# A change to a kernel

A Trainium2 kernel in Tile. Each change is traced through the code before it is run; then its result is given, and at the end why.

## The inputs

From the reference program:

~~~python
D_MODEL = 1024
BATCH = 1
SEQ = 512
DEPTH = 2
CTX_LEN = 256
GRID_W = 64
N_MOD = 6
RMS_EPS = 1e-6
NEG_INF = -1e30
D_POOL = D_MODEL // 2
POOL_WINDOWS = (2, 4, 8, 16)
D_POOL_GROUP = D_POOL // len(POOL_WINDOWS)
NA_HEAD_DIM = 64
D_NA = D_MODEL - D_POOL
NA_HEADS = D_NA // NA_HEAD_DIM
WIN_R = 8
WIN_C = 16
D_IN_EVEN = D_POOL + 3 * D_NA
RW_HEAD = 64
RW_HEADS = D_MODEL // RW_HEAD
DECAY_LORA = 64
AAA_LORA = 64
GATE_LORA = 128
GN_EPS = 64e-5
D_FF = 4 * D_MODEL
DEPTH_2 = 1
MLA_HEADS = 8
MLA_NOPE = 64
MLA_ROPE = 32
MLA_V = 64
MLA_Q_LORA = 512
MLA_KV_LORA = 256
DIL_HEADS = 8
DIL_HEAD_DIM = 64
DIL_PATTERNS = ((128, 1), (512, 4), (2048, 16))
DIL_WIDTH = DIL_HEADS * DIL_HEAD_DIM
MIX_WIDTH = MLA_HEADS * MLA_V + DIL_WIDTH
IN_COLS = MLA_Q_LORA + MLA_KV_LORA + MLA_ROPE + 3 * DIL_WIDTH
D_FF_2 = 2816
CONV_WIDTH = 3
ROPE_THETA = 10000.0
EPS = 1e-6
Q_BLOCK = 128
NEG_INF_2 = -1e30
_drawn_inputs = setup_inputs
def setup_inputs(seed=0):
    out = dict(first_inputs(seed))
    for name, value in second_inputs(seed + 1).items():
        if name != "x":
            out[name + "_2"] = value
    return out
def setup_inputs(seed=0):
    import zlib
    import numpy as np
    out = dict(_drawn_inputs(seed))
    spreads = {}
    factors = {'ev_rpb': 8.0,
     'rw_w1': 8.0,
     'rw_w2': 8.0,
     'rw_a0': 4.463,
     'rw_a1': 5.624,
     'rw_a2': 5.61,
     'rw_kk': 3.672,
     'rw_lnb': 8.0,
     'b_ada_2': 3.474,
     'g_mix_norm_2': 8.0,
     'g_q_lat_2': 8.0,
     'g_kv_lat_2': 8.0,
     'g_mla_q_nope_2': 8.0,
     'g_mla_q_pe_2': 8.0,
     'g_mla_k_nope_2': 8.0,
     'g_mla_k_pe_2': 8.0,
     'g_dil_q_2': 8.0,
     'g_dil_k_2': 8.0,
     'g_ffn_norm_2': 4.488,
     'b_conv_2': 8.0}
    for name, (base, spread) in spreads.items():
        noise = np.random.default_rng([zlib.crc32(name.encode()), seed]).standard_normal(out[name].shape)
        drawn = base * np.exp(spread * noise) if base else spread * noise
        out[name] = jnp.asarray(drawn.astype(out[name].dtype))
    for name, factor in factors.items():
        out[name] = (out[name] * factor).astype(out[name].dtype)
    return out
~~~

## The kernel

This version passes the check below. Parts that the changes do not touch are left out, as marked.

~~~python
import itertools
import math
from contextlib import ExitStack
import numpy as np
import concourse.bass as bass
import concourse.tile as tile
from concourse import mybir
F32 = mybir.dt.float32
F32R = mybir.dt.float32r
BF16 = mybir.dt.bfloat16
I32 = mybir.dt.int32
AF = mybir.ActivationFunctionType
ALU = mybir.AluOpType
AX = mybir.AxisListType
PSUM = bass.MemoryType.PSUM
DRAM = bass.MemoryType.DRAM
NX, NC_, D = 512, 256, 1024
NT = NX + NC_
NEG = -1e30
WSTART = (0, 8, 24, 32)
CH = 64
# ... lines 22 to 29 left out
def _colv(v):
    return np.ascontiguousarray(np.asarray(v, np.float32).reshape(-1, 128).T)
COLS = {}
def _cols_layout():
    names = [
# ... lines 35 to 41 stand in the diff
    o = 0
    for n, k in names:
        COLS[n] = (o, k)
        o += k
    return o
NCOLS = _cols_layout()
CST = {}
def _consts():
    parts = {}
# ... lines 51 to 69 left out
    parts["mdil"] = np.where(n > 0, np.log(np.maximum(n, 1)), NEG)
    s = np.arange(64)
    strict = (s[:, None] < s[None, :]).astype(float)
# ... lines 73 to 79 stand in the diff
    d32 = np.power(f32(10000.0), (f32(-2.0) * np.arange(16, dtype=f32) / f32(32)).astype(f32)).astype(f32)
    parts["invf"] = np.broadcast_to(np.concatenate([d64, d32]), (128, 48))
    o = 0
    cols = []
    for k, v in parts.items():
# ... lines 85 to 90 left out
def _na_index():
    idx = np.full((4, 128, 256), 15 * 31)
    for b in range(4):
        for r in range(8):
            for cl in range(16):
                c = 16 * b + cl
                cs = min(max(c - 8, 0), 48)
# ... lines 98 to 103 left out
def prep(inp):
# ... lines 105 to 108 left out
    cols = np.zeros((128, NCOLS), np.float32)
    def put(name, arr):
        o, n = COLS[name]
        assert arr.shape == (128, n), (name, arr.shape)
        cols[:, o:o + n] = arr
    put("c", _colv(g["c"]))
    put("cc", _colv(g["c_ctx"]))
    put("c2", _colv(g["c_2"]))
    put("adab0", _colv(g["ada_b"][0]))
    put("adab1", _colv(g["ada_b"][1]))
    put("adab2", _colv(g["b_ada_2"][0]))
# ... lines 120 to 132 stand in the diff
    put("gql", _colv(g["g_q_lat_2"]))
    put("gkl", _colv(g["g_kv_lat_2"]))
    one = np.ones(64, np.float32)
    put("gq", np.concatenate([g["g_mla_q_nope_2"][0], one])[:, None])
    put("gk", np.concatenate([g["g_mla_k_nope_2"][0], one])[:, None])
# ... lines 138 to 149 left out
    for i in range(2):
        a[f"w1_{i}"] = _units(g["mlp_w1"][i], 8, 256)
        w2 = g["mlp_w2"][i].reshape(8, 4, 128, 2, 512).transpose(0, 3, 2, 1, 4)
        a[f"w2_{i}"] = np.ascontiguousarray(w2).reshape(16, 128, 2048)
    rpb = g["ev_rpb"][0].reshape(8, 465)
    rpb = np.concatenate([rpb, np.full((8, 1), NEG, np.float32)], 1)
    a["nab"] = np.ascontiguousarray(rpb[:, _na_index()].transpose(1, 2, 0, 3)).reshape(4, 128, 8 * 256)
    for n in ("wr", "wk", "wv", "wo"):
# ... lines 158 to 169 stand in the diff
    a["wkpe"] = _units(win[:, 768:800], 8, 32)
    a["wqb"] = _units(g["w_q_b_2"][0], 4, 384)
    wkv = g["w_kv_b_2"][0].reshape(256, 8, 128)
    a["wkb"] = _units(np.ascontiguousarray(wkv[:, :, :64]).reshape(256, 512), 2, 512)
    a["wvb"] = _units(np.ascontiguousarray(wkv[:, :, 64:]).reshape(256, 512), 2, 512)
# ... lines 175 to 185 left out
            self.t[g] = [pool.tile([128, kb, n], F32R, name=f"{tag}_{g}{p}", tag=f"{tag}_{g}{p}") for p in ("hi", "lo")]
# ... lines 187 to 189 left out
        return [self.t[g[0]][p][:, k, g[3] % NX:g[3] % NX + g[2]] for p in (0, 1)]
class Scan:
    def __init__(self, prog):
# ... lines 193 to 219 stand in the diff
        self.side[q] = side
        return q
    def const(self, name):
        o, n = CST[name]
        t = self.cp.tile([128, n], F32, name="c_" + name)
        self.nc.sync.dma_start(t, self.p.i["cst"][:, o:o + n])
# ... lines 226 to 236 stand in the diff
    def interleave(self, work, steps, first=0):
        for k, i in enumerate(work):
            g = steps[first + k * (len(steps) - first) // len(work)]
            self.p.tc.add_manual_dep(i, g.name, mybir.DependencyInfo(mybir.DependencyClass.NoSync, mybir.DependencyReason.DATA), reason="interleave")
    def drop(self, q):
        q.release()
        self.pools.remove(q)
    def release(self, side):
        for q in [q for q in reversed(self.pools) if self.side[q] == side]:
            self.drop(q)
# ... lines 247 to 350 stand in the diff
            t = tmp[:, :(31 - s) * s].rearrange("p (a b) -> p a b", b=s)
# ... lines 352 to 358 stand in the diff
        for q in range(4):
# ... lines 360 to 448 stand in the diff
        nc.vector.tensor_scalar(v, Y[:, :8], 64e-5, None, ALU.add)
# ... lines 450 to 462 stand in the diff
        nc.vector.tensor_tensor(y, y, g, ALU.mult)
        nc.sync.dma_start(self.p.zd[rows, :], y)
class Prog:
    def __init__(self, tc, ins, out, dbg=None, stages=(0, 1, 2)):
        self.tc, self.nc, self.i, self.out, self.dbg = tc, tc.nc, ins, out, dbg
        self.stages = stages
        self.side = None
    def tap(self, name, ap):
        if self.dbg is not None and name in self.dbg:
            self.nc.sync.dma_start(self.dbg[name], ap)
    def col(self, name, j=0, n=1):
        o, k = COLS[name]
        return self.cols[:, o + j:o + j + n]
    def cst(self, name):
        o, n = CST[name]
        return self.cstt[:, o:o + n]
    def pt(self, tag, shape=(128, 512)):
        return self.psp[tag].tile(list(shape), F32, name=tag, tag=tag)
    def wload(self, src, n, queue=None):
# ... lines 482 to 484 left out
    def wsplit(self, src, n=2048, eng=None):
        nc = self.nc
        raw = self.wload(src, n)
        hi = self.wsp.tile([128, 2048], F32R, name="wh", tag="wh")
        lo = self.wsp.tile([128, 2048], F32R, name="wl", tag="wl")
        nc.scalar.copy(hi[:, :n], raw[:, :n])
        (eng or nc.vector).tensor_tensor(lo[:, :n], raw[:, :n], hi[:, :n], ALU.subtract)
        return hi, lo
    def mm3(self, out, lhs, rhs, first=True, last=True):
        mm = self.nc.tensor.matmul
        mm(out, lhs[0], rhs[0], start=first, stop=False)
        mm(out, lhs[0], rhs[1], start=False, stop=False)
        return mm(out, lhs[1], rhs[0], start=False, stop=last)
# ... lines 498 to 518 left out
        rb = rb or self.tmp.tile([128, 4, 128], F32, name="rb", tag="t")
# ... lines 520 to 523 left out
            nc.tensor.matmul(bc[:, tt * 128:(tt + 1) * 128], rb[:, tt, :], self.cst("ident"), start=True, stop=True)
# ... lines 525 to 534 left out
        ps = self.pt(f"s{g}")
# ... lines 536 to 539 left out
                nc.tensor.matmul(ps[:, :256], self.cst("one").to_broadcast([128, 128]), sq, start=i == 0, stop=i == len(blocks) - 1)
# ... lines 541 to 555 left out
            nc.tensor.transpose(ps[:, 256 + tt * 128:384 + tt * 128], acc[:, tt * 128:(tt + 1) * 128], self.cst("ident"))
# ... lines 557 to 560 left out
        return self.bcast(r, 256, ps, rb=self.gt(g).rearrange("p (t k) -> p t k", t=2))
    def modulate(self, blocks, g, bc, acol, scol, hi, lo, f32=None):
# ... lines 563 to 620 left out
        ps = self.pt(self.adatag)
        for v in range(nv):
            for m in range(2):
                nc.tensor.transpose(ps[:, (m * nv + v) * 128:(m * nv + v + 1) * 128], acc[v][:, m * 128:(m + 1) * 128], self.cst("ident"))
# ... lines 625 to 654 left out
        sums = {}
# ... lines 656 to 673 left out
    def run(self):
        tc, nc = self.tc, self.nc
        with ExitStack() as ctx:
            E = ctx.enter_context
            self.const = E(tc.tile_pool(name="const", bufs=1))
# ... lines 679 to 684 left out
            self.cols = c.tile([128, NCOLS], F32, name="cols")
            nc.sync.dma_start(self.cols, self.i["cols"])
            n = sum(CST["inve"])
            self.cstt = c.tile([128, n], F32, name="cst")
# ... lines 689 to 700 left out
        self.xp = self.tc.alloc_tile_pool(name=self.uniq("xp"), bufs=1, side="right")
# ... lines 702 to 708 left out
    def psum_swap(self, old, **bufs):
        for t in reversed(old):
            self.psp.pop(t).release()
        for t, b in bufs.items():
            self.psp[t] = self.tc.alloc_tile_pool(name="ps_" + t, bufs=b, space=PSUM)
# ... lines 714 to 787 left out
        def products():
            for u, g in [(u, g) for u in range(2) for g in groups] + self.pair_order(2, fine):
                _, v, n, o = g
                if u not in w:
                    w[u] = self.wsplit(self.i[wname][u])
                for m in range(2):
                    ps = self.pt("mm")
                    for k in range(8):
                        s = slice(k * 256 + m * 128, k * 256 + (m + 1) * 128)
                        self.mm3(ps[:, :n], (w[u][0][:, s], w[u][1][:, s]), cat(k, g), k == 0, k == 7)
                    nc.scalar.copy(y[:, u * 2 + m, o:o + n], ps[:, :n])
                if u == 3:
                    yield g
# ... lines 801 to 883 left out
    def even_mixer(self, act, ap, kv, h):
        tc, nc = self.tc, self.nc
        vd = self.dram.tile([NX, 512], F32, name="v_rows")
# ... lines 887 to 910 left out
        self.side = self.ada_vec("ada0", "adab0", self.vecs01(), range(8, 20), self.mod[0])
        with ExitStack() as ctx:
            E = ctx.enter_context
# ... lines 914 to 999 left out
        ps = self.pt("st")
        nc.tensor.matmul(ps[:, :n], poolw[:, gi * 128:(gi + 1) * 128], t[:, :n], start=True, stop=True)
        nc.scalar.activation(po[:, gi, o:o + n], ps[:, :n], AF.Copy, scale=self.col("psc", gi))
    def attend(self, p2, qt, b, qP, kT, vd, vctx, chi, clo):
        nc = self.nc
        O = self.pt("st")
# ... lines 1006 to 1049 left out
        else:
            dst = lambda t: t[:, :, :NX].rearrange("p k (r b c) -> p k r b c", r=8, b=4)[:, :, :, b, :]
            src = O.rearrange("p (k r c) -> p k r c", k=4, r=8)
        self.split_sb(dst(chi), dst(clo), src)
    def pv(self, pool, out, es, vs):
# ... lines 1055 to 1060 left out
                nc.tensor.transpose(pt[:, i * 128:(i + 1) * 128], e[:, i * 128:(i + 1) * 128], self.cst("ident"))
# ... lines 1062 to 1064 left out
        for i in range(n):
            for hh in range(2):
                bi = nc.tensor.matmul(out[hh * 64:(hh + 1) * 64], vs[hh][i], pTs[hh][:, i * 128:(i + 1) * 128], start=i == 0, stop=i == n - 1)
        return bi
# ... lines 1069 to 1079 stand in the diff
        scan.rest()
# ... lines 1081 to 1090 stand in the diff
        for u in range(4):
            nc.sync.dma_start(w[u], self.i["wo"][u])
        scan.rest(z[:, 7, :])
# ... lines 1094 to 1098 left out
        for m in range(8):
            for n in range(2):
                ps, o = self.pt("a"), slice(n * 256, n * 256 + 256)
                for k in range(early):
                    bi = nc.tensor.matmul(ps[:, :256], wcol(m, k), z[:, k, o], start=k == 0, stop=k == early - 1)
# ... lines 1104 to 1107 left out
        self.psum(mm=4, s0=1, s1=1, s2=1, b=1)
        self.adatag = "b"
        self.xp = tc.alloc_tile_pool(name="xp", bufs=1)
# ... lines 1111 to 1123 left out
        with ExitStack() as ctx:
            E = ctx.enter_context
# ... lines 1126 to 1134 left out
    def features(self, A1, bcs, xd):
# ... lines 1136 to 1138 left out
        mp, p2, hp, xxp = pool("l1m", 1), pool("l1f", 2), pool("l1h", 1), pool("l1x", 1)
# ... lines 1140 to 1150 left out
        parts = (("c", 0, NC_), ("x", 0, 255), ("x", 255, 257))
# ... lines 1152 to 1164 left out
        lp = pool("l1l", 1)
        self.tmp = pool("tmp", 3)
        self.psum(mm=4, st=3, a=1)
# ... lines 1168 to 1178 left out
        both, xo = self.groups(), (("x", 0, NX, 0),)
# ... lines 1180 to 1186 left out
        def evac_dir(dst, ps, o, n, func):
            nc.scalar.activation(dst[0:64, o:o + n], ps[0:64, :n], func)
            nc.scalar.activation(dst[64:128, o:o + n][:, ::-1], ps[64:128, :n], func)
        def split(t, n):
            hi, lo = (lp.tile([128, NT], F32R, name=k, tag=k, bufs=2) for k in ("lr_hi", "lr_lo"))
            self.split_sb(hi[:, :n], lo[:, :n], t[:, :n])
# ... lines 1193 to 1209 stand in the diff
        def gates(t):
            hi, lo = t
            w = self.wsplit(self.i["g2w"], 1024)
# ... lines 1213 to 1220 left out
        pss = [(self.pt("mm"), self.pt("mm")) for _ in both_lora]
# ... lines 1222 to 1224 left out
        ts = []
        for (_, _, func), ps in zip(both_lora, pss):
            t = p2.tile([128, NT], F32, name="lr", tag="rev")
# ... lines 1228 to 1253 stand in the diff
                if u:
                    w = self.wsplit(self.i[wname][u])
                for ms in ((0, 1),) if u == 0 else ((0,), (1,)):
                    pss = [[self.pt("mm") for g in groups] for m in ms]
# ... lines 1258 to 1264 left out
        def evac_k(b, pss):
            t = p2.tile([128, NT], F32, name="kblk", tag="kblk")
            kk = p2.tile([128, NT], F32, name="kkblk", tag="kkblk")
            kc = self.col("kk", b)
            ss = self.pt("st")
            for i, (ps, o, n) in enumerate(((pss[0], 0, NC_), (pss[1], NC_, NX))):
                nc.scalar.copy(t[:, o:o + n], ps[:, :n])
                sq = self.tmp.tile([128, 512], F32, name="sq", tag="t")
                nc.scalar.activation(sq[:, :n], ps[:, :n], AF.Square, scale=kc)
                for tt in range(n // 128):
                    c = (o // 128 + tt) * 2
                    nc.tensor.matmul(ss[:, c:c + 2], sq[:, tt * 128:(tt + 1) * 128], self.cst("sel1"), start=True, stop=True)
            v = self.small.tile([128, 12], F32, name="kkv", tag="kkv")
            nc.vector.tensor_scalar(v, ss[:, :12], 1e-24, None, ALU.max)
            r = self.rsqrt_small(v, 12)
# ... lines 1280 to 1292 stand in the diff
        nc.sync.dma_start(flip, self.i["cst"][:, o:o + n])
        def values(first):
            w, act = first
            later = lambda: None
            for u in range(4):
                if u:
                    w = self.wsplit(self.i["wv"][u])
                cs = slice(u * 256, (u + 1) * 256)
                pairs = ((NX, 0), (0, NC_), (256, NC_ + 256))
                pss = [self.pt("mm") for _ in pairs]
# ... lines 1303 to 1314 left out
                    vt = p2.tile([128, NT], F32, name="vt", tag="kblk")[:, :512]
# ... lines 1316 to 1345 left out
        scan = Scan(self)
# ... lines 1347 to 1351 left out
    def dense(self, ps, n, w, stride, off, act, o=0):
        hi, lo = act
# ... lines 1354 to 1385 left out
        for name, o, c0, half in (("qd", 0, 0, 32), ("kd", 64, 0, 32), ("q", 128, 32, 16), ("k", 160, 32, 16)):
# ... lines 1387 to 1401 left out
        sq = t2.tile([128, 512], F32, name="sq", tag="sq")[:, :h * c].rearrange("p (h c) -> p h c", h=h)
# ... lines 1403 to 1417 left out
    def stage2(self, bcs):
# ... lines 1419 to 1421 left out
        with ExitStack() as ctx:
            E = ctx.enter_context
# ... lines 1424 to 1433 left out
            t2 = ctx1.enter_context(tc.tile_pool(name="s2t", bufs=2))
            y2 = ctx1.enter_context(tc.tile_pool(name="s2y", bufs=4))
            small, self.small = self.small, ctx1.enter_context(tc.tile_pool(name="s2small", bufs=3))
            with ExitStack() as ctx2:
                E2 = ctx2.enter_context
                h1 = E2(tc.tile_pool(name="s2h", bufs=1))
# ... lines 1440 to 1473 left out
                        nc.tensor.transpose(ps[:, tt * 32:(tt + 1) * 32], kp[:, tt * 128:(tt + 1) * 128], self.cst("ident")[0:32, 0:32])
# ... lines 1475 to 1511 left out
                    def turn(u=u, ys=ys):
                        for m in range(2):
                            ps = self.pt("t")
                            for tt in range(4):
                                nc.tensor.transpose(ps[:, tt * 128:(tt + 1) * 128], ys[tt // 2][:, tt % 2 * 256 + m * 128:tt % 2 * 256 + (m + 1) * 128],
                                                    self.cst("ident"))
                            b = (u - 3) % 2 * 2 + m
                            if u < 5:
                                nc.scalar.activation(QD[:, b], ps, AF.Copy, scale=0.125)
                            else:
                                nc.scalar.copy(KD[:, b], ps)
# ... lines 1523 to 1531 left out
                        nc.tensor.transpose(ps[0:96, tt * 128:(tt + 1) * 128], ys[tt][:, h], self.cst("ident"))
# ... lines 1533 to 1620 left out
        self.psum(mm=6, s0=1, s1=1)
# ... lines 1622 to 1699 left out
    ins = {k: nc.dram_tensor(f"in_{k}_dram", v.shape, mybir.dt.from_np(v.dtype), kind="ExternalInput").ap() for k, v in arrays.items()}
# ... lines 1701 to 1706 left out
~~~

## The check

Each version is built for the chip and then run in the instruction-level simulator with its race detector on. The run must end, and the outputs must be finite and agree with the reference within bounds. A version can fail by a data race, a semaphore race, a deadlock, NaN or inf, wrong values, a read of memory that it has not written, or a refusal by the build. The simulator fills memory that was never written with NaN and refuses most reads of bytes that still belong to an earlier tile. Tile gives a tile its slot at its first write; tiles of one tag take their slots in the order in which the code first writes them, while other ready work may be reordered; a deadlock over slots is found when the kernel is built. The race detector takes semaphore waits and drains, with what follows from them, as order. Queue order serves between TensorE's matmuls and transposes, except in the row-tile case below; on another engine it does not order a compute instruction's write after an earlier compute instruction's read, whatever the distance. It also counts as data races, when nothing orders them, two engines on one PSUM bank and 32-partition quadrant, reads included; two matmuls from different row tiles of one tiling mode into one bank and quadrant; and two Pool instructions in which different Q7 cores both read or both write the same 16 partitions, the cores being counted from each operand's start partition. A wait on an engine's compute instruction covers its earlier compute instructions. Most reads of SBUF or PSUM bytes last written under another tensor's name are refused, padding included.

## Change 1, to the kernel above

~~~diff
--- before.py
+++ after.py
@@ -35,7 +35,7 @@
         ("c", 8), ("cc", 8), ("c2", 8),
         ("adab0", 48), ("adab1", 48), ("adab2", 48),
         ("ng", 64), ("psc", 4), ("mu", 48),
-        ("w0", 16), ("a0", 16), ("kk", 8), ("ka", 16), ("rk", 16), ("lng", 8), ("lnb", 8),
+        ("w0", 16), ("a0", 16), ("kk", 8), ("ka", 8), ("rk", 8), ("lng", 8), ("lnb", 8),
         ("gmix", 8), ("gql", 4), ("gkl", 2), ("gq", 1), ("gk", 1), ("gffn", 8),
         ("conv", 132), ("bconv", 44),
     ]
@@ -73,7 +73,7 @@
     incl = (s[:, None] <= s[None, :]).astype(float)
     blk = np.concatenate([strict, incl], 1)
     parts["mscan"] = np.concatenate([blk, blk], 0)
-    parts["mdiag"] = np.tile(strict[:32, :32], (4, 1))
+    parts["bdiag"] = np.kron(np.eye(2), np.ones((64, 64)))
     parts["flip"] = np.eye(128)[::-1]
     f32 = np.float32
     d64 = np.power(f32(10000.0), (f32(-2.0) * np.arange(32, dtype=f32) / f32(64)).astype(f32)).astype(f32)
@@ -120,13 +120,11 @@
     put("ng", _colv(g["norm_g"]))
     put("psc", _colv(g["ev_pool_scale"]))
     put("mu", _colv(g["rw_mu"]))
-    dj = lambda v: np.ascontiguousarray(v.reshape(2, 16, 64).transpose(0, 2, 1).reshape(128, 16))
-    dup = lambda v: np.concatenate([v.reshape(16, 64).T] * 2, 0)
-    put("w0", dj(g["rw_w0"][0]))
-    put("a0", dj(g["rw_a0"][0]))
+    put("w0", _colv(g["rw_w0"]))
+    put("a0", _colv(g["rw_a0"]))
     put("kk", _colv(g["rw_kk"]))
-    put("ka", dup(g["rw_ka"]))
-    put("rk", dup(g["rw_rk"]))
+    put("ka", _colv(g["rw_ka"]))
+    put("rk", _colv(g["rw_rk"]))
     put("lng", _colv(g["rw_lng"]))
     put("lnb", _colv(g["rw_lnb"]))
     put("gmix", _colv(g["g_mix_norm_2"]))
@@ -158,12 +156,8 @@
         a[n] = _units(g["rw_" + n][0], 8, 256)
     lora = np.concatenate([g["rw_w1"][0, 0], g["rw_w1"][0, 1], g["rw_a1"][0, 0], g["rw_a1"][0, 1], g["rw_g1"][0]], 1)
     a["lora1"] = _units(lora, 8, 128)
-    for n, key in (("w2bd", "rw_w2"), ("a2bd", "rw_a2")):
-        bd = np.zeros((128, 16, 128), np.float32)
-        w = g[key][0].reshape(2, 64, 16, 64)
-        bd[:64, :, :64] = w[0]
-        bd[64:, :, 64:] = w[1]
-        a[n] = bd.reshape(128, 2048)
+    for n in ("w2", "a2"):
+        a["rw" + n] = np.ascontiguousarray(g["rw_" + n][0]).reshape(128, 1024)
     a["g2w"] = np.ascontiguousarray(g["rw_g2"][0])
     win = g["w_in_2"][0]
     a["win2"] = _units(np.concatenate([win[:, :768], win[:, 800:]], 1), 8, 256)
@@ -193,27 +187,27 @@
         self.p, self.nc = prog, prog.nc
         nc = self.nc
         self.pools, self.side = [], {}
-        self.cp = self.cp0 = self.pool("sc_c", 1, "right")
+        self.cp = self.pool("sc_c", 1, "right")
         self.sp = self.pool("sc_s", 1, "right")
-        self.hp, self.lp = {0: self.pool("sc_h0", 1, "right")}, {True: self.pool("sc_l0", 1, "right")}
+        self.hp = {0: self.pool("sc_h0", 1, "right")}
         self.fp = self.pool("sc_f", 1, "right")
-        self.mscan, self.mdiag = self.const("mscan"), self.const("mdiag")
+        self.mscan, self.bdiag = self.const("mscan"), self.const("bdiag")
         self.mreset = self.cp.tile([128, NT], BF16, name="mreset")
         nc.vector.memset(self.mreset, 1.0)
         nc.vector.memset(self.mreset[:, ::CH], 0.0)
-        self.P = self.cp.tile([128, 2, NT // CH, 1 + CH], F32, name="P")
-        nc.gpsimd.memset(self.P, 0.0)
-        for d in range(2):
-            nc.vector.memset(self.P[d * 64:d * 64 + 64, d, :, 0:1], 1.0)
-        self.al = self.cp.tile([128, 2, 16], F32, name="al")
-        self.be = self.cp.tile([128, 2, 16], F32, name="be")
-        ka = prog.col("ka", 0, 16)
-        for slot in range(2):
-            rb, rk = (slice(0, 64), slice(64, 128)) if slot == 0 else (slice(64, 128), slice(0, 64))
-            nc.vector.memset(self.al[rb, slot, :], -0.5)
-            nc.vector.memset(self.be[rb, slot, :], -0.5)
-            nc.vector.tensor_scalar(self.al[rk, slot, :], ka[rk], 0.5, None, ALU.mult)
-            nc.vector.tensor_scalar(self.be[rk, slot, :], ka[rk], -0.5, 1.0, ALU.mult, ALU.add)
+        self.P, self.Ld = {}, {}
+        self.fixed(0)
+        self.al = self.cp.tile([128, 8], F32, name="al")
+        self.be = self.cp.tile([128, 8], F32, name="be")
+        ka = prog.col("ka", 0, 8)
+        nc.vector.tensor_scalar(self.al, ka, 0.5, None, ALU.mult)
+        nc.vector.tensor_scalar(self.be, ka, -0.5, 1.0, ALU.mult, ALU.add)
+    def fixed(self, i):
+        nc = self.nc
+        P = self.P[i] = self.cp.tile([128, 2, NT // CH, 1 + CH], F32, name=f"P{i}")
+        nc.vector.memset(P[:, :, :, 0:1], 1.0)
+        Ld = self.Ld[i] = self.cp.tile([128, 32, 32], F32, name=f"Ld{i}")
+        nc.gpsimd.memset(Ld[:, 24:, :], 0.0)
     def pool(self, name, bufs, side="left"):
         q = self.p.tc.alloc_tile_pool(name=name, bufs=bufs, side=side)
         self.pools.append(q)
@@ -226,11 +220,12 @@
         return t
     def late(self):
         nc = self.nc
-        self.p.psum_swap(("mm", "v"), b0=1, b1=1, y=2)
+        self.p.psum_swap(("mm", "v"), u=2, z=1, y=1)
         self.cp = self.pool("sc_c1", 1)
-        self.tmp, self.zp = self.pool("tmp", 3), self.pool("sc_z", 2)
-        self.lp[False] = self.pool("sc_l1", 1)
-        self.hp[1], self.hp[2] = self.pool("sc_h1", 1), self.pool("sc_h2", 1)
+        self.tmp, self.zp = self.pool("tmp", 3), self.pool("sc_z", 3)
+        self.vp, self.xp = self.pool("sc_v", 2), self.pool("sc_x", 1)
+        self.hp[1] = self.pool("sc_h1", 1)
+        self.fixed(1)
         self.T = self.cp.tile([128, 24, 64], F32, name="T")
         for q in (0, 2):
             nc.gpsimd.memset(self.T[q * 32:q * 32 + 32, :, 32:64], 0.0)
@@ -247,104 +242,94 @@
     def front(self, blk):
         nc = self.nc
         C0 = math.exp(-0.5)
-        NP = NT // CH
+        NP, NPC = NT // CH, NC_ // CH
         ident = self.p.cst("ident")
-        rows = slice(blk * 128, (blk + 1) * 128)
-        fp, P, al, be = self.fp, self.P, self.al, self.be
-        Ld = self.lp[blk % 2 == 0].tile([128, 32, 64], F32, name="Ld", tag="Ld")
-        nc.gpsimd.memset(Ld[:, 24:, :], 0.0)
-        vb = fp.tile([128, NX], F32, name="vb", tag="vb")
+        fp, hp, P, Ld = self.fp, self.hp[blk % 2], self.P[blk % 2], self.Ld[blk % 2]
         dr = (slice(0, 64), slice(64, 128))
-        PC = self.cp0.tile([128, 2, NP], F32, name="PC", tag="PC", bufs=4)
-        heads = []
-        def products(g, hd, Gs, bk):
-            p0, na, G = g * 4, 4 if g else 2, Gs[g]
-            nc_ = 8 // na
-            mask = self.mscan.rearrange("p (a t) -> p a t", a=2)
-            for c0 in range(0, 4, nc_):
-                cs = slice(c0, c0 + nc_)
-                ps = self.p.pt("a").rearrange("p (c a t) -> p c a t", c=nc_, a=na)
-                for c in range(nc_):
-                    nc.tensor.matmul(ps[:, c], bk[g][:, c0 + c].rearrange("p a t -> p (a t)"), G[:, :na, c0 + c, :], start=True, stop=True)
-                for d in range(2):
-                    o = dr[1 - d]
-                    nc.vector.tensor_tensor(G[o, d, cs], ps[o, :, d, :], mask[o, 0:1].to_broadcast([64, nc_, CH]), ALU.mult)
-                    a, us = d * 64, slice(hd * NP + p0 + c0, hd * NP + p0 + c0 + nc_)
-                    nc.scalar.copy(Ld[a:a + 32, us, :], ps[a:a + 32, :, d, :])
-                    nc.scalar.copy(Ld[a + 32:a + 64, us, 0:32], ps[a + 32:a + 64, :, d, 32:64])
-                if g:
-                    nc.vector.tensor_tensor(G[:, 6:8, cs].rearrange("p d c t -> p c d t"), ps[:, :, 2:4, :],
-                                            mask[:, 1:2].unsqueeze(1).to_broadcast([128, nc_, 2, CH]), ALU.mult)
-        def turn(g, Gs, bk):
-            pt = self.p.pt("a")
-            for c in range(4):
-                nc.tensor.transpose(pt[:, c * 128:(c + 1) * 128], bk[g][:, c].rearrange("p a t -> p (a t)"), ident)
-            b = 4 if g else 2
-            nc.scalar.copy(Gs[g][:, b:b + 2].rearrange("p d c k -> p c d k"), pt.rearrange("p (c d k) -> p c d k", c=4, d=2))
-        for hd in range(2):
-            h = blk * 2 + hd
-            def load(name, n, src):
-                t = fp.tile([128, n], F32, name=name, tag=name)
-                nc.sync.dma_start(t, src[h])
-                return t
-            base0, base1, rd = load("base0", NT, self.p.b0), load("base1", NT, self.p.b1), load("rdup", NX, self.p.rd)
-            s, ta = load("sg", NT, self.p.sd), load("ta", NT, self.p.td)
+        v3 = lambda t: t.rearrange("p (c t) -> p c t", t=CH)
+        def load(name, n, src, bufs=None):
+            t = fp.tile([128, n], F32, name=name, tag=name, bufs=bufs)
+            nc.sync.dma_start(t, src)
+            return t
+        k, kk, r = load("kin", NT, self.p.kd[blk]), load("kkin", NT, self.p.kkd[blk]), load("rin", NX, self.p.rd[blk])
+        order = (lambda t: ((slice(0, NT), t),),
+                 lambda t: ((slice(0, NC_), t[:, NC_ - 1::-1]), (slice(NC_, NT), t[:, :NC_ - 1:-1])))
+        brk = hp.tile([128, 128], F32, name="brk")
+        nc.gpsimd.tensor_scalar(brk, self.bdiag, self.p.col("rk", blk), None, ALU.mult)
+        bon = self.p.pt("a")
+        TW, A = [], []
+        for d in range(2):
+            s, ta = load("sg", NT, self.p.sd[blk, d]), load("ta", NT, self.p.td[blk, d])
             cs = fp.tile([128, NT], F32, name="cs", tag="cs")
-            v3 = lambda t: t.rearrange("p (c t) -> p c t", t=CH)
             nc.vector.tensor_tensor_scan(cs, self.mreset, s, 0.0, ALU.mult, ALU.add)
-            for d in range(2):
-                nc.scalar.activation(P[dr[d], d, :, 1:], v3(cs)[dr[d]], AF.Exp, scale=-C0)
-                nc.vector.tensor_copy(PC[dr[d], hd, :], P[dr[d], d, :, CH])
+            nc.scalar.activation(P[:, d, :, 1:], v3(cs), AF.Exp, scale=-C0)
             nc.scalar.activation(cs, cs, AF.Exp, scale=C0)
-            f0 = fp.tile([128, NT], F32, name="f0", tag="sg")
-            nc.scalar.activation(f0, ta, AF.Identity, scale=al[:, 0, h:h + 1], bias=be[:, 0, h:h + 1])
-            nc.scalar.activation(ta, ta, AF.Identity, scale=al[:, 1, h:h + 1], bias=be[:, 1, h:h + 1])
-            nc.vector.tensor_tensor(f0, f0, base0, ALU.mult)
-            nc.vector.tensor_tensor(ta, ta, base1, ALU.mult)
-            bk = []
+            bk = fp.tile([128, NP, 3, CH], F32, name="bk", tag="bk", bufs=2)
+            f = bk[:, :, 1, :]
+            nc.scalar.activation(f, v3(ta), AF.Identity, scale=self.al[:, blk:blk + 1], bias=self.be[:, blk:blk + 1])
+            for o, t in order[d](kk):
+                nc.vector.scalar_tensor_tensor(ta[:, o], ta[:, o], 1.0, t, ALU.add, ALU.mult)
+            for o, t in order[d](k):
+                c = slice(o.start // CH, o.stop // CH)
+                nc.vector.tensor_tensor(f[:, c], f[:, c], v3(t), ALU.mult)
+            pr = fp.tile([128, NX], F32, name="prod", tag="sg")
+            nc.vector.tensor_tensor(v3(pr), v3(r if d == 0 else r[:, ::-1]), f[:, NPC:], ALU.mult)
+            nc.tensor.matmul(bon, brk, pr if d == 0 else pr[:, ::-1], start=d == 0, stop=d == 1)
+            nc.vector.tensor_tensor(bk[:, :, 0, :], v3(ta), v3(cs), ALU.mult)
+            nc.vector.tensor_tensor(f, f, v3(cs), ALU.mult)
+            nc.scalar.copy(bk[dr[1], :, 2, :], bk[dr[1], :, 0, :])
+            ac, al = hp.tile([128, NPC, 1, CH], F32, name=f"ac{d}"), hp.tile([128, NP - NPC, 2, CH], F32, name=f"al{d}")
+            ks = (kk[:, :NC_], kk[:, NC_:]) if d == 0 else (kk[:, NC_ - 1::-1], kk[:, :NC_ - 1:-1])
+            for t, x, ps in ((ac, ks[0], slice(0, NPC)), (al, ks[1], slice(NPC, NP))):
+                nc.vector.scalar_tensor_tensor(t[:, :, 0, :], v3(x), -0.5, P[:, d, ps, :CH], ALU.mult, ALU.mult)
+            nc.vector.tensor_tensor(al[:, :, 1, :], v3(r if d == 0 else r[:, ::-1]), P[:, d, NPC:, 1:], ALU.mult)
+            tw = [hp.tile([128, 8 if i else 4, 2, 3 if i else 2, CH], F32, name=f"tw{d}{i}") for i in range(2)]
+            side = lambda h, c: bk[dr[h], c, h:h + 2, :].rearrange("p a t -> p (a t)")
             for g in range(3):
-                t = fp.tile([128, 4, 2, CH], F32, name="bk", tag="bk", bufs=4)
-                gs = slice(g * 4, g * 4 + 4)
-                nc.vector.tensor_tensor(t[:, :, 0, :], v3(f0)[:, gs], v3(cs)[:, gs], ALU.mult)
-                nc.vector.tensor_tensor(t[:, :, 1, :], v3(ta)[:, gs], v3(cs)[:, gs], ALU.mult)
-                bk.append(t)
-            Gs = []
-            for g in range(3):
-                G = self.hp[blk % 3].tile([128, 8 if g else 4, 4, CH], F32, name="G", tag=f"G{g > 0}", bufs=4 if g else 2)
-                gs = slice(g * 256, (g + 1) * 256)
-                for d, kk in enumerate((base0, base1)):
-                    nc.vector.tensor_tensor(G[:, d], v3(kk[:, gs]), P[:, d, g * 4:(g + 1) * 4, :CH], ALU.mult)
-                if g:
-                    r = v3(rd[:, (g - 1) * 256:g * 256]).unsqueeze(1).to_broadcast([128, 2, 4, CH])
-                    nc.vector.tensor_tensor(G[:, 2:4], r, P[:, :, g * 4:(g + 1) * 4, 1:], ALU.mult)
-                Gs.append(G)
-            pr = fp.tile([128, NX], F32, name="prod", tag="cs")
-            nc.vector.tensor_tensor(pr[0:64, :], rd[0:64, :], ta[0:64, NC_:], ALU.mult)
-            nc.vector.tensor_tensor(pr[64:128, :][:, ::-1], rd[64:128, :], f0[64:128, NC_:], ALU.mult)
-            bon = self.p.pt("a")
-            vr = slice(hd * 64, hd * 64 + 64)
-            nc.tensor.matmul(bon[vr, :], self.p.col("rk", h).to_broadcast([128, 64]), pr, start=True, stop=True)
-            nc.scalar.copy(vb[vr, :], bon[vr, :])
-            heads.append(Gs)
-            for g in range(4):
-                if g < 3:
-                    products(g, hd, Gs, bk)
-                if g:
-                    turn(g - 1, Gs, bk)
-        nc.sync.dma_start(self.p.bd[rows, :], vb)
-        self.now = blk, heads, Ld, PC
+                na, t = (2, tw[1][:, g * 4 - 4:g * 4]) if g else (1, tw[0])
+                pss = [self.p.pt("a")[:, :4 * na * CH].rearrange("p (c a t) -> p c a t", c=4, a=na) for h in range(2)]
+                for c in range(4):
+                    for h in range(2):
+                        rhs = al[dr[h], (g - 1) * 4 + c] if g else ac[dr[h], c]
+                        nc.tensor.matmul(pss[h][:, c], side(h, g * 4 + c), rhs.rearrange("p a t -> p (a t)"), start=True, stop=True)
+                for h in range(2):
+                    mask = self.mscan.rearrange("p (a t) -> p a t", a=2)[:, :na].unsqueeze(1).to_broadcast([128, 4, na, CH])
+                    nc.vector.tensor_tensor(t[:, :, h, :na, :], pss[h], mask, ALU.mult)
+                if g == 1:
+                    continue
+                n, c0 = (8, 4) if g else (4, 0)
+                pts = [self.p.pt("a") for h in range(2)]
+                for c in range(n):
+                    for h in range(2):
+                        nc.tensor.transpose(pts[h][:, c * 64:(c + 1) * 64], side(h, c0 + c), ident[dr[h], dr[h]])
+                for h in range(2):
+                    nc.scalar.copy(tw[g > 0][:, :, h, na, :], pts[h][:, :n * 64].rearrange("p (c k) -> p c k", k=64))
+                for q in range(4):
+                    rows = slice(q * 32, q * 32 + 32)
+                    nc.scalar.copy(Ld[rows, d * NP + c0:d * NP + c0 + n], tw[g > 0][rows, :, q // 2, 0, q % 2 * 32:q % 2 * 32 + 32])
+            TW.append(tw)
+            A.append((ac, al))
+        vb = hp.tile([128, NX], F32, name="vb")
+        nc.scalar.copy(vb, bon)
+        self.now = blk, TW, A, vb
     def rest(self, z=None):
         nc = self.nc
-        NP = NT // CH
-        blk, heads, Ld, PC = self.now
+        NP, NPC = NT // CH, NC_ // CH
+        blk, TW, A, vb = self.now
+        P, Ld = self.P[blk % 2], self.Ld[blk % 2]
         rows = slice(blk * 128, (blk + 1) * 128)
         dr = (slice(0, 64), slice(64, 128))
         T = self.T
+        tw = lambda d, p: TW[d][1][:, p - NPC] if p >= NPC else TW[d][0][:, p]
+        V = self.vp.tile([128, 2, NP, 64], F32, name="V")
+        for d in range(2):
+            for h in range(2):
+                cols = slice(blk * 128 + h * 64, blk * 128 + h * 64 + 64)
+                nc.sync.dma_start(V[dr[1 - h], d], self.p.vt[d, :, cols].rearrange("(c t) k -> t c k", t=CH))
         sp = self.sp
         M = sp.tile([128, 32, 32], F32, name="M")
         tmp = sp.tile([128, 32 * 32], F32, name="Mt", tag="Mt")
-        nc.gpsimd.tensor_tensor(Ld[:, :24, :32], Ld[:, :24, :32], self.mdiag.unsqueeze(1).to_broadcast([128, 24, 32]), ALU.mult)
-        nc.vector.transpose(M, Ld[:, :, :32].rearrange("p u t -> p t u"))
+        nc.vector.transpose(M, Ld.rearrange("p u t -> p t u"))
         for s in range(1, 31):
             a = M[:, s + 1:, s:s + 1].to_broadcast([128, 31 - s, s])
             b = M[:, s:s + 1, :s].to_broadcast([128, 31 - s, s])
@@ -352,7 +337,7 @@
             nc.gpsimd.tensor_tensor(t, a, b, ALU.mult)
             nc.gpsimd.tensor_tensor(M[:, s + 1:, :s], M[:, s + 1:, :s], t, ALU.add)
         nc.gpsimd.memset(M.rearrange("p a b -> p (a b)")[:, 0:1024:33], 1.0)
-        Tt = Ld[:, :, :32]
+        Tt = Ld
         Dd = sp.tile([128, 32, 32], F32, name="Dd", tag="Mt")
         nc.vector.transpose(Tt.rearrange("p u t -> p t u"), M)
         nc.vector.transpose(Dd.rearrange("p u s -> p s u"), M.rearrange("p t s -> p s t"))
@@ -360,89 +345,87 @@
             r = slice(q * 32, q * 32 + 32)
             c0 = (q % 2) * 32
             nc.scalar.copy(T[r, :, c0:c0 + 32], Dd[r, :24, :])
-        for hd in range(2):
+        F = sp.tile([128, 24, 32], F32, name="F")
+        for d in range(2):
+            us = slice(d * NP, (d + 1) * NP)
             fps = self.p.pt("f")
             for p in range(NP):
-                for d in range(2):
-                    a, b = d * 64, d * 64 + 32
-                    nc.tensor.matmul(fps[b:b + 32, p * 32:(p + 1) * 32], Ld[a:a + 32, hd * NP + p, 32:64], Dd[a:a + 32, hd * NP + p, :],
+                for h in range(2):
+                    a, b = h * 64, h * 64 + 32
+                    nc.tensor.matmul(fps[b:b + 32, p * 32:(p + 1) * 32], tw(d, p)[a:a + 32, h, 0, 32:64], Dd[a:a + 32, d * NP + p, :],
                                      start=True, stop=True)
-            Fs = Ld[:, hd * NP:(hd + 1) * NP, 32:64]
-            for d in range(2):
-                b = d * 64 + 32
-                nc.scalar.copy(Fs[b:b + 32], fps[b:b + 32, :NP * 32].rearrange("p (c k) -> p c k", k=32))
+            for h in range(2):
+                b = h * 64 + 32
+                nc.scalar.copy(F[b:b + 32, us], fps[b:b + 32, :NP * 32].rearrange("p (c k) -> p c k", k=32))
             tps = self.p.pt("f")
             for p in range(NP):
-                for d in range(2):
-                    a, b = d * 64, d * 64 + 32
-                    nc.tensor.matmul(tps[b:b + 32, p * 32:(p + 1) * 32], Tt[b:b + 32, hd * NP + p, :], Fs[b:b + 32, p, :],
-                                     start=True, stop=True)
-            for d in range(2):
-                b = d * 64 + 32
-                nc.scalar.copy(T[b:b + 32, hd * NP:(hd + 1) * NP, 0:32], tps[b:b + 32, :NP * 32].rearrange("p (c k) -> p c k", k=32))
-        def fold(g):
+                for h in range(2):
+                    b = h * 64 + 32
+                    nc.tensor.matmul(tps[b:b + 32, p * 32:(p + 1) * 32], Tt[b:b + 32, d * NP + p, :], F[b:b + 32, d * NP + p, :], start=True, stop=True)
+            for h in range(2):
+                b = h * 64 + 32
+                nc.scalar.copy(T[b:b + 32, us, 0:32], tps[b:b + 32, :NP * 32].rearrange("p (c k) -> p c k", k=32))
+        FX = [self.xp.tile([128, 4, 2, 2 if g else 1, CH], F32, name=f"FX{g}") for g in range(3)]
+        for g in range(3):
             n = 2 if g else 1
-            for hd in range(2):
-                G = heads[hd][g]
-                pp = self.p.pt("f").rearrange("p (c a k) -> p c a k", c=4, a=2)
-                for c in range(4):
+            for c0 in range(0, 4, 4 // n):
+                pp = self.p.pt("f").rearrange("p (c d k) -> p c d k", c=4 // n, d=2)
+                for c in range(4 // n):
                     for d in range(2):
-                        nc.tensor.matmul(pp[dr[d], c, :n, :], T[dr[d], hd * NP + g * 4 + c, :],
-                                         G[dr[d], 4 + d:8:2, c, :] if g else G[dr[d], 2 + d, c, :].unsqueeze(1), start=True, stop=True)
-                for d in range(2):
-                    o = G[dr[d], 4 + d:8:2] if g else G[dr[d], 2 + d].unsqueeze(1)
-                    nc.scalar.copy(o.rearrange("p a c k -> p c a k"), pp[dr[d], :, :n, :])
+                        for h in range(2):
+                            nc.tensor.matmul(pp[dr[h], c, d], T[dr[h], d * NP + g * 4 + c0 + c, :],
+                                             tw(d, g * 4 + c0 + c)[dr[h], h, 1:].rearrange("p a k -> p (a k)"), start=True, stop=True)
+                nc.scalar.copy(FX[g][:, c0:c0 + 4 // n].rearrange("p c d a k -> p c d (a k)"), pp)
         Y = self.p.pt("y")
-        ZU = [None] * (NP + 1)
-        def new_zu(p):
-            t = self.zp.tile([128, 2, 2, 2, 64], F32, name="ZU", tag=f"ZU{blk % 2}")
-            if p < NP:
-                for d in range(2):
-                    r = slice(64, 128) if d == 0 else slice(0, 64)
-                    src = self.p.vt[d, p * CH:(p + 1) * CH, rows]
-                    nc.sync.dma_start(t[r, d].rearrange("p z h k -> p z (h k)"), src.unsqueeze(1).to_broadcast([64, 2, 128]))
-            return t
-        ZU[0] = new_zu(0)
-        for d in range(2):
-            nc.gpsimd.memset(ZU[0][d * 64:d * 64 + 64, d, 0], 0.0)
-        for g in range(3):
-            fold(g)
+        each = [(h, d) for h in range(2) for d in range(2)]
+        yc = lambda p, d: slice((p - 4) * 64, (p - 3) * 64) if d == 0 else slice((NP - 1 - p) * 64, (NP - p) * 64)
+        val = lambda h, d, p: V[dr[1 - h], d, p]
+        for p in range(NPC, NP):
+            for h, d in each:
+                nc.tensor.matmul(Y[dr[h], yc(p, d)], val(h, d, p), tw(d, p)[dr[1 - h], h, 1, ::1 - 2 * d], start=p == NPC and d == 0, stop=False)
+        def begin(p):
+            U = self.p.pt("u")
+            for h, d in each:
+                bi = nc.tensor.matmul(U[dr[h], d * 64:d * 64 + 64], tw(d, p)[dr[1 - h], h, 0], val(h, d, p), start=d == 0, stop=p == 0 and d == 1)
+            return U, bi
         steps = self.steps = []
+        Z, (U, bi) = None, begin(0)
         for p in range(NP):
+            g, c = p // 4, p % 4
+            at = [A[d][1][:, p - NPC] if g else A[d][0][:, p] for d in range(2)]
             if p + 1 < NP:
-                ZU[p + 1] = new_zu(p + 1)
-            zu, g, c = ZU[p], p // 4, p % 4
-            ps = self.p.pt(f"b{blk % 2}")
-            h3 = lambda o: ps[:, o:o + 128].rearrange("p (h k) -> p h k", h=2)
-            x3, z3 = h3(0), h3(128)
-            for hd in range(2):
-                for d in range(2):
-                    bi = nc.tensor.matmul(x3[dr[d], hd, :], heads[hd][g][:, d, c, :], zu[:, d, 0, hd, :], start=True, stop=True)
+                zq = self.p.pt("z")[:, :128].rearrange("p (d k) -> p d k", d=2)
+                for h, d in each:
+                    nc.tensor.matmul(zq[dr[h], d], tw(d, p)[dr[1 - h], h, 2 if g else 1], val(h, d, p), start=d == 0, stop=False)
+            if Z is not None:
+                for h, d in each:
+                    bi = nc.tensor.matmul(U[dr[h], d * 64:d * 64 + 64], at[d][dr[h], 0], Z[dr[h], d], start=False, stop=d == 1)
             steps.append(bi.ins)
-            nc.scalar.copy(zu[dr[0], 0, 1], x3[dr[0]])
-            nc.vector.tensor_copy(zu[dr[1], 1, 1], x3[dr[1]])
+            X = self.zp.tile([128, 2, 64], F32, name="X")
+            nc.scalar.copy(X, U[:, :128].rearrange("p (d k) -> p d k", d=2))
+            Zn = None
             if p + 1 < NP:
-                for hd in range(2):
-                    for d in range(2):
-                        nc.tensor.matmul(z3[dr[d], hd, :], self.p.cst("ident")[:, dr[d]], zu[:, d, 0, hd, :], start=True, stop=False)
-                        bi = nc.tensor.matmul(z3[dr[d], hd, :], heads[hd][g][:, (4 if g else 2) + d, c, :], zu[:, d, 1, hd, :], start=False, stop=True)
+                if Z is not None:
+                    nc.tensor.matmul(zq, self.p.cst("ident"), Z, start=False, stop=False)
+                U, bn = begin(p + 1)
+                for h, d in each:
+                    bi = nc.tensor.matmul(zq[dr[h], d], FX[g][dr[h], c, d, 1 if g else 0], X[dr[h], d], start=False, stop=d == 1)
                 steps.append(bi.ins)
-                for d in range(2):
-                    nc.vector.tensor_tensor(ZU[p + 1][dr[d], d, 0], z3[dr[d]], PC[dr[d], :, p].unsqueeze(2).to_broadcast([64, 2, 64]), ALU.mult)
-            if p >= 4:
-                yc = slice((p - 4) * 64, (p - 3) * 64), slice((NP - 1 - p) * 64, (NP - p) * 64)
-                for d in range(2):
-                    for hd in range(2):
-                        tk = slice(None, None, 1 - 2 * d)
-                        for i in range(2):
-                            nc.tensor.matmul(Y[dr[hd], yc[d]], zu[:, d, i, hd, :], heads[hd][g][:, 2 + 4 * i + d, c, tk],
-                                             start=p == 4 and d + i == 0, stop=p == NP - 1 and d + i == 2)
+                Zn = self.zp.tile([128, 2, 64], F32, name="Z")
+                nc.vector.tensor_tensor(Zn, zq, P[:, :, p, CH:].to_broadcast([128, 2, 64]), ALU.mult)
+            if g:
+                for h, d in each:
+                    tk = slice(None, None, 1 - 2 * d)
+                    nc.tensor.matmul(Y[dr[h], yc(p, d)], Z[dr[h], d], at[d][dr[h], 1, tk], start=False, stop=False)
+                    nc.tensor.matmul(Y[dr[h], yc(p, d)], X[dr[h], d], FX[g][dr[h], c, d, 0, tk], start=False, stop=p == NP - 1 and d == 1)
+            Z = Zn
         y = self.tmp.tile([128, NX], F32, name="ysb", tag="t")
         nc.scalar.copy(y, Y)
         if blk == 0:
             self.p.tap("ysum0", y)
         sq = self.tmp.tile([128, 512], F32, name="sq", tag="t")
         nc.scalar.activation(sq, y, AF.Square)
+        Y = self.p.pt("f")
         for tt in range(4):
             nc.tensor.matmul(Y[:, tt * 2:tt * 2 + 2], sq[:, tt * 128:(tt + 1) * 128], self.p.cst("sel64"), start=True, stop=True)
         v = self.p.small.tile([128, 8], F32, name="gnv", tag="gnv")
@@ -450,13 +433,12 @@
         r = self.p.rsqrt_small(v, 8, sqrt=False)
         g = self.tmp.tile([128, NX], F32, name="rb", tag="t")
         bc = self.p.bcast(r, NX, Y, ng=2, rb=g.rearrange("p (t k) -> p t k", k=128))
-        vb = sq
-        nc.sync.dma_start(vb, self.p.vd[rows, :])
-        nc.sync.dma_start(g, self.p.bd[rows, :])
-        nc.gpsimd.tensor_tensor(vb, vb, g, ALU.mult)
+        vd = sq
+        nc.sync.dma_start(vd, self.p.vd[rows, :])
+        nc.gpsimd.tensor_tensor(vd, vd, vb, ALU.mult)
         nc.sync.dma_start(g, self.p.gd[rows, :])
         nc.vector.scalar_tensor_tensor(y, y, self.p.col("lng", blk), bc, ALU.mult, ALU.mult)
-        nc.vector.scalar_tensor_tensor(y, y, self.p.col("lnb", blk), vb, ALU.add, ALU.add)
+        nc.vector.scalar_tensor_tensor(y, y, self.p.col("lnb", blk), vd, ALU.add, ALU.add)
         if z is not None:
             nc.vector.tensor_tensor(z, y, g, ALU.mult)
             return
@@ -1069,11 +1051,11 @@
     def layer1(self, bcs):
         tc, nc = self.tc, self.nc
         dt = lambda n, shape: self.dram.tile(shape, F32, name=n)
-        self.b0, self.b1 = dt("b0", [16, 128, NT]), dt("b1", [16, 128, NT])
-        self.rd, self.vd = dt("rd", [16, 128, NX]), dt("vd", [D, NX])
+        self.kd, self.kkd = dt("kd", [8, 128, NT]), dt("kkd", [8, 128, NT])
+        self.rd, self.vd = dt("rd", [8, 128, NX]), dt("vd", [D, NX])
         self.vt = dt("vt", [2, NT, D])
-        self.zd, self.gd, self.bd = dt("zd", [D, NX]), dt("gd", [D, NX]), dt("bd", [D, NX])
-        self.sd, self.td = dt("sd", [16, 128, NT]), dt("td", [16, 128, NT])
+        self.zd, self.gd = dt("zd", [D, NX]), dt("gd", [D, NX])
+        self.sd, self.td = dt("sd", [8, 2, 128, NT]), dt("td", [8, 2, 128, NT])
         xd = dt("xd", [128, 8, NX])
         scan = self.features(self.make_cols(1, self.col("ng", 32, 8), 1, 0, True), bcs, xd)
         scan.late()
@@ -1081,10 +1063,9 @@
         for blk in range(1, 7):
             scan.front(blk)
             scan.rest()
-            if blk == 5:
-                scan.drop(scan.hp[2])
         scan.front(7)
         scan.drop(scan.fp)
+        scan.drop(scan.hp[0])
         wop = tc.alloc_tile_pool(name="l1w", bufs=1, side="right")
         z, yp = wop.tile([128, 8, NX], F32, name="z"), wop.tile([128, 8, NX], F32, name="yp")
         w = [wop.tile([128, 2048], F32, name=f"wo{u}") for u in range(4)]
@@ -1193,17 +1174,18 @@
             return hi, lo
         def lora2(wname, t, bias, dst, sigmoid):
             hi, lo = t
-            w = self.wsplit(self.i[wname])
-            for h in range(16):
-                s = slice(h * 128, (h + 1) * 128)
-                u = p2.tile([128, NT], F32, name="lr_out", tag=("kblk", "kkblk", "rev")[h % 3])
+            w = self.wsplit(self.i[wname], 1024)
+            for i in range(16):
+                b, d = i // 2, i % 2
+                s, rows = slice(b * 128, (b + 1) * 128), slice(d * 64, d * 64 + 64)
+                u = p2.tile([128, NT], F32, name="lr_out", tag=("kblk", "kkblk", "rev")[i % 3])
                 for o, n in ((0, 512), (512, 256)):
                     ps = self.pt("mm")
-                    self.mm3(ps[:, :n], (w[0][:, s], w[1][:, s]), (hi[:, o:o + n], lo[:, o:o + n]))
-                    nc.scalar.activation(u[:, o:o + n], ps[:, :n], AF.Tanh, scale=0.5, bias=bias[:, h:h + 1])
+                    self.mm3(ps[:, :n], (w[0][rows, s], w[1][rows, s]), (hi[rows, o:o + n], lo[rows, o:o + n]))
+                    nc.scalar.activation(u[:, o:o + n], ps[:, :n], AF.Tanh, scale=0.5, bias=bias[:, d * 8 + b:d * 8 + b + 1])
                 if sigmoid:
                     nc.gpsimd.tensor_scalar(u, u, 0.5, 0.5, ALU.mult, ALU.add)
-                nc.sync.dma_start(dst[h], u)
+                nc.sync.dma_start(dst[b, d], u)
         hw = lp.tile([128, 2, 16], F32, name="hw")
         nc.vector.tensor_scalar(hw[:, 0, :], self.col("w0", 0, 16), 0.5, None, ALU.mult)
         nc.vector.tensor_scalar(hw[:, 1, :], self.col("a0", 0, 16), 0.5, None, ALU.mult)
@@ -1228,26 +1210,17 @@
             evac_dir(t, ps[0], 0, NC_, func)
             evac_dir(t, ps[1], NC_, NX, func)
             ts.append(split(t, NT))
-        lora2("w2bd", ts[0], hw[:, 0], self.sd, True)
+        lora2("rww2", ts[0], hw[:, 0], self.sd, True)
         ps = self.pt("mm")
         lora(5, 2, ("x", 0, NX), ps)
         t = p2.tile([128, NT], F32, name="lr", tag="rev")
         nc.scalar.activation(t[:, :NX], ps, AF.Tanh, scale=0.5)
         nc.vector.tensor_scalar(t[:, :NX], t[:, :NX], 0.5, 0.5, ALU.mult, ALU.add)
         tg = split(t, NX)
-        lora2("a2bd", ts[1], hw[:, 1], self.td, False)
+        lora2("rwa2", ts[1], hw[:, 1], self.td, False)
         first = lambda j, wname, groups: (self.wsplit(self.i[wname][0]), mix(j, groups))
         wk = first(2, "wk", both)
         gates(tg)
-        def rev(src, n, b, fwd, bwd):
-            r = p2.tile([128, NT], F32, name="rev", tag="rev")
-            if n == NT:
-                nc.gpsimd.tensor_copy(r[:, 0:NC_][:, ::-1], src[:, 0:NC_])
-                nc.gpsimd.tensor_copy(r[:, NC_:NT][:, ::-1], src[:, NC_:NT])
-            else:
-                nc.gpsimd.tensor_copy(r[:, 0:n][:, ::-1], src)
-            nc.sync.dma_start(fwd[2 * b:2 * b + 2, 0:64, :], src)
-            nc.sync.dma_start(bwd[2 * b:2 * b + 2, 64:128, :], r[:, :n])
         def proj(first, wname, groups, evac):
             w, act = first
             for u in range(4):
@@ -1280,13 +1253,13 @@
             for o, n in ((0, NC_), (NC_, NX)):
                 bc = self.bcast(r[:, o // 64:(o + n) // 64], n, ng=2)
                 nc.vector.scalar_tensor_tensor(kk[:, o:o + n], t[:, o:o + n], kc, bc[:, :n], ALU.mult, ALU.mult)
-            rev(t, NT, b, self.b1, self.b0)
-            rev(kk, NT, b, self.b0, self.b1)
+            nc.sync.dma_start(self.kd[b], t)
+            nc.sync.dma_start(self.kkd[b], kk)
         proj(wk, "wk", both, evac_k)
         def evac_r(b, pss):
             t = p2.tile([128, NT], F32, name="rblk", tag="kblk")
             nc.scalar.copy(t[:, :NX], pss[0])
-            rev(t[:, :NX], NX, b, self.rd, self.rd)
+            nc.sync.dma_start(self.rd[b], t[:, :NX])
         proj(first(0, "wr", xo), "wr", xo, evac_r)
         flip = mp.tile([128, 128], F32, name="flip")
         o, n = CST["flip"]
~~~

### Trace

1. The hunks, in order.
- `ka`, `rk` shrink to 8 columns; `mdiag` becomes `bdiag`; `w0`, `a0` become `_colv`, column d*8+b.
- `rww2`, `rwa2` are [128,1024], row d*64+lora.
- `Scan.__init__`: `fixed(i)` makes `P{i}`, `Ld{i}` [128,32,32]; `al`, `be` [128,8].
- `late`: PSUM tags `u=2, z=1, y=1`; pools `sc_v`, `sc_x`, `sc_z` with 3 bufs.
- `front`: partitions are now head h, d is a loop; new `brk`, `ac`, `tw`, `pss`, `pts`; changed `bon`, `bk`, `al`, `vb`.
- `rest`: new `V`, `F`, `FX`, `U`, `zq`, `X`, `Z`; the norm uses a `pt("f")` tile.
- `layer1`: DRAM `kd`, `kkd`, `rd`, `sd`, `td` reshaped; `hp[0]` dropped after `front(7)`.
- `lora2`: 64-row operands; `rev` removed.

2. `lora2`. i=0: b=0, d=0, rows 0:64, bias column 0. i=1: rows 64:128, column 8. i=15: b=7, d=1, column 15. Every `mm3` writes its own `pt("mm")` tile from a single row range, so no bank holds two row tiles at once. `dst[b, d]` fits [8,2,128,NT]. `wsplit(...,1024)` writes [:, :1024] and s ends at 1024.

3. PSUM tag `a` in `front`. `bon` is first written at d=0 and stays live until `nc.scalar.copy(vb, bon)`. `pss[0]` and `pss[1]` are written alternately and both read afterwards. In code order three tiles of the tag are live together. The `psum` line that sizes `a` for the scan is left out; the printed `a=1` precedes the LoRA part. Bank count: the new tags take 2+1+1 = 4 banks, the old took 1+1+2 = 4, so the total is unchanged.

4. `front` reads. `side(0,c)` is `bk[0:64,c,0:2]`, slots 0 and 1, both written on all partitions. `side(1,c)` is `bk[64:128,c,1:3]`; slot 2 is written by `nc.scalar.copy(bk[dr[1], :, 2, :], ...)`. `P[:, d, ps, :CH]` reads column 0 (memset in `fixed`) and 1..63 (the Exp). `tw[0]` slot 0 comes from g=0 products, slot 1 from the transposes; `tw[1]` slots 0:2 from g=1 and g=2, slot 2 from g=2 with n=8, c0=4. `Ld` rows: d=0 gives 0:4 and 4:12, d=1 gives 12:16 and 16:24, and 24: is the memset in `fixed`. All are written before the read.

5. Row tiles in `front`. h=0 uses rows 0:64 into `pss[0]`, h=1 rows 64:128 into `pss[1]`: two live tiles, two banks. `pts[h]` is split the same way, 8*64 = 512 columns at most. `bon` uses 128 rows. These writes are kept apart by the per-h tiles.

6. Slots of `fp`. `pr` has tag `sg`, one slot; `s` has its last read in the scan before `pr` is written, and the d=1 load of `s` follows the `bon` matmul that reads `pr`. `bk` has `bufs=2` for d=0 and d=1. The slot order has no cycle there.

7. `F` and `T` in `rest`. `fps` quadrant 1 is written only from rows 0:32, quadrant 3 only from rows 64:96; `tps` quadrant 1 from rows 32:64, quadrant 3 from 96:128. One row tile per quadrant. `F[b:b+32, us]` is written before `tps` reads it. `FX`: `pp[dr[h], c, d]` from rows `dr[h]`; g=0 gives [128,4,2,64], g=1 gives [128,2,2,128] twice, and the right side is 1*64 or 2*64 columns. Each partition half has one row tile here as well.

8. `V`. `V[dr[1 - h], d]` is loaded for all four (h,d), so `val(h,d,p)` sits on the opposite half from head h. It matches `tw(d,p)[dr[1 - h], h, ...]`, the k-side rows of the products.

9. Does a bank and quadrant of `U` receive matmuls from two row tiles? `begin(p)` writes `U[dr[h], d*64:...]` from rows `dr[1 - h]`. For h=0 that is partitions 0:64 (quadrants 0 and 1), rows 64:128, 64 by 64 tile. The accumulation `matmul(U[dr[h], ...], at[d][dr[h], 0], Z[dr[h], d])` writes the same partitions from rows 0:64, same 64 by 64 mode. At p=1 the second waits for `Z`, written by VectorE from `zq` of p=0. That write waits on the `FX` matmuls into `zq`, which are issued after `begin(1)`. A wait on a TensorE instruction covers its earlier ones, so `begin(1)` is ordered before the accumulation. The line `U, bn = begin(p + 1)` placed ahead of the `FX` matmuls closes this for every p.

10. The same question for `zq`. First writes: rows `dr[1 - h]` into `zq[dr[h], d]`. Last writes: `FX[g][dr[h], ...]`, `X[dr[h], d]`, rows `dr[h]`. `X` is a ScalarE copy of `U`.
- p=1..10: the copy waits on the `U` accumulation, issued after the first `zq` writes, so they are covered.
- p=0: `Z is None`, no accumulation. `nc.scalar.copy(X, U...)` waits only on `begin(0)`, which was issued before the loop. The four opening `zq` matmuls come after `begin(0)` and are not covered by that wait.
- The operands of the last writes at p=0 are `FX[0]` and `X`; neither producer depends on the opening `zq` matmuls. `begin(1)` in between waits on a `u` slot and on `V`, `tw`, none derived from `zq`.
So at p=0 `zq[0:64]` is written from rows 64:128 and then from rows 0:64 with queue order only. The Trainium skill, page "PSUM — Partial Sum Buffer", states that different row tiles cannot use one bank at the same time and software must synchronise them. Tile gives two TensorE instructions queue order only, and the check counts this pair as a data race.

11. `Y`. The opening loop writes `Y[dr[h]]` from rows `dr[1 - h]`, issued before `begin(0)`. The later writes at p=4 use rows `dr[h]` and wait on `Z` and `X`, whose chain reaches back to `begin(0)`, which covers the opening loop. Written-bits: `start` only at p=4, d=0 per half; d=0, p=4 fills columns 0:64, d=1, p=4 fills 448:512 by overwrite, and p=11, d=0 then adds there. That sequence is consistent.

12. Bits of `U` and `zq`. `start=d == 0` clears the half's quadrants, d=1 overwrites columns 64:128, later matmuls add. The identity matmul adds `Z` over [128,2,64], all bits set.

13. Drops. `front(7)` uses `hp[1]`; `rest` for block 6 has finished with `hp[0]` before `drop`. The right side releases `fp` then `hp[0]`, the reverse of allocation. `vb` lives in `hp[blk % 2]` and is read in `rest` of the same block.

14. Weighing. The slot count of tag `a` is unseen and could stop the build, as could SBUF space, whose total cannot be formed. The one fault in the printed lines is step 10: at p=0 of block 0's `rest`, two row tiles of the 64 by 64 mode write `zq` in one bank and quadrant with no semaphore chain between them. A reordering that moved the opening `zq` matmuls ahead of `begin(0)` would hide it, but they have the same inputs and come later in the code. The forecast is a data race on PSUM.

Verdict before the run: it fails with a data race (chance of passing: 22 in 100).

### Result

The version failed with a data race.

~~~text
PsumBankConflict: PSUM bank conflict (core 0): PE WRITE(z_14132) and the earlier PE WRITE(z_14132) both use PSUM bank 6, partitions 64-95, and nothing orders them: the earlier instruction is PE instruction #7277 and engine PE is only synchronized with PE instructions through #7276. PSUM collision: two Tensor Engine matmuls from different row tiles (stationary operands at SBUF partitions 0 and 64, tiling mode 64x64) write the same PSUM bank quadrant (partitions 64-127 and 64-127) without ordering. The PE array runs different row tiles of one tiling mode concurrently; on trn2 this is NRT error 1004 (PSUM_COLLISION) at 4 or more fp32 columns per matmul and silently wrong sums at 1-2 columns.
Prior Instruction I-14136 :  PE Matmult out=[dt.float32@z_14132_set+32832:[[512, 64], [1, 64]]] in=[dt.float32@V_13848_set+768:[[1536, 64], [1, 64]], dt.float32@tw10_12898_set+192:[[1024, 64], [1, 64]]] start_tensor_calc=False stop_tensor_calc=False tile_size=(64, 64) tile_position=(0, 64) 
Current Instruction I-14146 :  PE Matmult out=[dt.float32@z_14132_set+32768:[[512, 64], [1, 64]]] in=[dt.float32@X_14137_set+8192:[[128, 64], [1, 64]], dt.float32@FX0_14033_set+32768:[[512, 64], [1, 64]]] start_tensor_calc=False stop_tensor_calc=False tile_size=(64, 64) tile_position=(64, 64) 
~~~

## Why change 1 failed

Another version passed the same check. Against the failing version:

~~~diff
--- before.py
+++ after.py
@@ -388,15 +388,18 @@
             for h, d in each:
                 bi = nc.tensor.matmul(U[dr[h], d * 64:d * 64 + 64], tw(d, p)[dr[1 - h], h, 0], val(h, d, p), start=d == 0, stop=p == 0 and d == 1)
             return U, bi
+        def zbegin(p):
+            zq = self.p.pt("z")[:, :128].rearrange("p (d k) -> p d k", d=2)
+            for h, d in each:
+                nc.tensor.matmul(zq[dr[h], d], tw(d, p)[dr[1 - h], h, 2 if p >= NPC else 1], val(h, d, p), start=d == 0, stop=False)
+            return zq
         steps = self.steps = []
-        Z, (U, bi) = None, begin(0)
+        Z, zq, (U, bi) = None, zbegin(0), begin(0)
         for p in range(NP):
             g, c = p // 4, p % 4
             at = [A[d][1][:, p - NPC] if g else A[d][0][:, p] for d in range(2)]
-            if p + 1 < NP:
-                zq = self.p.pt("z")[:, :128].rearrange("p (d k) -> p d k", d=2)
-                for h, d in each:
-                    nc.tensor.matmul(zq[dr[h], d], tw(d, p)[dr[1 - h], h, 2 if g else 1], val(h, d, p), start=d == 0, stop=False)
+            if 0 < p < NP - 1:
+                zq = zbegin(p)
             if Z is not None:
                 for h, d in each:
                     bi = nc.tensor.matmul(U[dr[h], d * 64:d * 64 + 64], at[d][dr[h], 0], Z[dr[h], d], start=False, stop=d == 1)
~~~

The rule comes from the message and from the Trainium skill, page "PSUM — Partial Sum Buffer": matmuls from different row tiles of one tiling mode into one bank and quadrant need synchronisation. Queue order does not count.

I-14136 is the last opening `zq` matmul at p=0: `V` +768 is d=1, `tw10` +192 is h=1, slot 1, rows 0:64. I-14146 is the `FX[g]`, `X` matmul for h=1, d=0, rows 64:128. Both write partitions 64-127.

At p=0 `Z is None`, so `nc.scalar.copy(X, U...)` waits only on `begin(0)`. PE is synchronized through #7276, likely the end of `begin(0)`, and I-14136 is #7277. For p=1..10 the `U` accumulation follows the opening writes, and the copy's wait covers them. The earlier kernel wrote `z3` from 128-row operands only.

The repair line `Z, zq, (U, bi) = None, zbegin(0), begin(0)` issues the opening writes first, and `if 0 < p < NP - 1` skips them at p=0. The wait behind `X` then covers them. This is real order, though it rests on the scheduler keeping that issue order.

The page reports error 1004 on trn2 when such writes overlap. Here a ScalarE copy stands ahead of I-14146, so an actual overlap depends on timing (not run).

The trace in hindsight. Step 10 decided it: at p=0 the wait behind `X` reaches only `begin(0)`.

Its words "The four opening `zq` matmuls ... are not covered" overstate: PE is synchronized through #7276, so of the instructions up to I-14136 only #7277 itself is uncovered. The reported pair is on partitions 64-127, h=1, not "`zq[0:64]`"; the other three opening writes were likely scheduled earlier.

Step 14's "the same inputs" is false: `begin(0)` reads slot 0 of `tw`, the opening writes slot 1. The message does not name the block.

Step 3 rested on left-out lines; the build succeeded, which settles tag `a` and SBUF space. The pass bears out steps 9 and 11.

To carry over. When a change accumulates into one PSUM bank and quadrant from two row tiles of one tiling mode, find for every trip, between the two groups of matmuls, a cross-engine wait that covers all of the first group, or an explicit drain. Check the first trip separately, where a branch such as `if Z is not None` skips the instruction that carries the order.
